# A change to a kernel

A Trainium2 kernel in Tile. Each change is traced through the code before it is run; then its result is given, and at the end why.

## The inputs

From the reference program:

~~~python
D_MODEL = 1024
BATCH = 1
SEQ = 1024
DEPTH = 1
GRID_W = 64
CTX_LEN = 256
N_HEADS = 8
HEAD_DIM = 64
ATTN_W = N_HEADS * HEAD_DIM
WIN_ROWS_MAX = 8
WIN_COLS = 16
FOURIER_GROUPS = 4
FOURIER_GROUP_DIM = 64
FOURIER_W = FOURIER_GROUPS * FOURIER_GROUP_DIM
CONV_W = 256
CONV_K = 31
N_BRANCHES = 3
NORM_EPS = 1e-6
IN_SIZES = (ATTN_W,) * 4 + (FOURIER_W,) * 2 + (CONV_W,) * 3 + (D_MODEL,) * N_BRANCHES
IN_W = sum(IN_SIZES)
kernel_name = 'hybrid_natten_fourier_conformer_prefix_block'
_drawn_inputs = setup_inputs
def setup_inputs(seed: int = 0) -> dict:
    key = jax.random.key(seed)
    ks = jax.random.split(key, 20)
    def nrm(k, shape, s):
        return jax.random.normal(k, shape, jnp.float32) * s
    return {
        'x': nrm(ks[0], (BATCH, SEQ, D_MODEL), 1.0),
        'c': nrm(ks[1], (BATCH, D_MODEL), 1.0),
        'ctx': nrm(ks[2], (BATCH, CTX_LEN, D_MODEL), 1.0),
        'c_ctx': nrm(ks[3], (D_MODEL,), 1.0),
        'w_mod': nrm(ks[4], (DEPTH, D_MODEL, 3 * D_MODEL), 0.5 * D_MODEL ** -0.5),
        'b_mod': nrm(ks[5], (DEPTH, 3 * D_MODEL), 0.01),
        'g_pre': 1.0 + nrm(ks[6], (DEPTH, D_MODEL), 0.02),
        'g_post': 1.0 + nrm(ks[7], (DEPTH, D_MODEL), 0.02),
        'w_in': nrm(ks[8], (DEPTH, D_MODEL, IN_W), D_MODEL ** -0.5),
        'rpb': nrm(ks[9], (DEPTH, N_HEADS, 2 * WIN_ROWS_MAX - 1, 2 * WIN_COLS - 1), 0.5),
        'w_four': nrm(ks[10], (DEPTH, FOURIER_W, FOURIER_W), FOURIER_W ** -0.5),
        'conv_dw': nrm(ks[11], (DEPTH, CONV_K, CONV_W), CONV_K ** -0.5),
        'conv_db': nrm(ks[12], (DEPTH, CONV_W), 0.01),
        'conv_ln_g': 1.0 + nrm(ks[13], (DEPTH, CONV_W), 0.02),
        'conv_ln_b': nrm(ks[14], (DEPTH, CONV_W), 0.01),
        'w_pw': nrm(ks[15], (DEPTH, CONV_W, CONV_W), CONV_W ** -0.5),
        'p_attn': nrm(ks[16], (DEPTH, ATTN_W, D_MODEL), ATTN_W ** -0.5),
        'p_four': nrm(ks[17], (DEPTH, FOURIER_W, D_MODEL), FOURIER_W ** -0.5),
        'p_conv': nrm(ks[18], (DEPTH, CONV_W, D_MODEL), CONV_W ** -0.5),
        'w_out': nrm(ks[19], (DEPTH, D_MODEL, D_MODEL), D_MODEL ** -0.5),
    }
def setup_inputs(seed=0):
    import zlib
    import numpy as np
    out = dict(_drawn_inputs(seed))
    spreads = {}
    factors = {'b_mod': 5.172,
     'g_pre': 6.523,
     'g_post': 25.982,
     'rpb': 5.323,
     'conv_db': 50.985,
     'conv_ln_g': 39.654,
     'conv_ln_b': 64.0}
    for name, (base, spread) in spreads.items():
        noise = np.random.default_rng([zlib.crc32(name.encode()), seed]).standard_normal(out[name].shape)
        drawn = base * np.exp(spread * noise) if base else spread * noise
        out[name] = jnp.asarray(drawn.astype(out[name].dtype))
    for name, factor in factors.items():
        out[name] = (out[name] * factor).astype(out[name].dtype)
    return out
~~~

## The kernel

This version passes the check below. Parts that the changes do not touch are left out, as marked.

~~~python
import math
from contextlib import ExitStack
import numpy as np
import concourse.bass as bass
import concourse.tile as tile
from concourse import mybir
from concourse._compat import with_exitstack
from concourse.masks import make_identity
F32 = mybir.dt.float32
F32R = mybir.dt.float32r
BF16 = mybir.dt.bfloat16
AF = mybir.ActivationFunctionType
ALU = mybir.AluOpType
PSUM = bass.MemoryType.PSUM
DRAM = bass.MemoryType.DRAM
P = 128
D = 1024
T = 1024
TC = 256
KT = D // P
EPS = 1e-6
OFF = 1.0e30
BIG = 3.0e38
GW = 64
ROWS = T // GW
CONV_K = 31
PADL = CONV_K // 2
RPB_R0 = 5
RPB_ROWS = 26
RPB_PITCH = 32
# ... lines 31 to 33 left out
COL_BSH, COL_BSC, COL_GPRE, COL_C, COL_DB, COL_LG, COL_LB, COL_DW = 0, 8, 16, 24, 40, 42, 44, 46
NCOL = COL_DW + 2 * CONV_K
def dap(ap, offset, dims):
    return bass.AP(tensor=ap.tensor, offset=ap.offset + offset, ap=dims)
def f32(ap):
    return ap.bitcast(F32)
@with_exitstack
def block_kernel(ctx: ExitStack, tc: tile.TileContext, x, ctxt, wmodp, wgate,
# ... lines 42 to 44 left out
    def after(later, earlier):
        tc.add_manual_dep(later.ins, earlier.ins.name,
                          mybir.DependencyInfo(mybir.DependencyClass.NoSync, mybir.DependencyReason.DATA),
                          reason="issue order")
    def pools(stack, **kw):
        return stack.enter_context(tc.tile_pool(reuse_waits="tile", **kw))
    dpool = ctx.enter_context(tc.tile_pool(name="dpool", bufs=1, space=DRAM))
    vd = dpool.tile([T + TC, D], F32, name="vd")
    fcd = dpool.tile([8, P, T], F32, name="fcd")
    thd = dpool.tile([16, P, T], F32, name="thd")
    wsd = dpool.tile([8, P, 1024], F32, name="wsd")
    cst = ctx.enter_context(tc.tile_pool(name="cst", bufs=1))
    wp = ctx.enter_context(tc.tile_pool(name="wp", bufs=2))
    hstack = ctx.enter_context(ExitStack())
    hp = pools(hstack, name="hp", bufs=1)
    colt = cst.tile([P, NCOL], F32, name="colt")
    sp.dma_start(colt, cols)
    ident = cst.tile([P, P], F32, name="ident")
    make_identity(nc, ident)
    mhalf = cst.tile([P, 1], F32, name="mhalf")
    pool.memset(mhalf, -0.5)
    ones = cst.tile([P, P], F32, name="ones")
    pool.memset(ones, 1.0)
    hb = cst.tile([P, 4], F32, name="hb")
    dve.tensor_scalar(out=hb, in0=colt[:, COL_LG:COL_LG + 4], scalar1=0.5, scalar2=None, op0=ALU.mult)
    hh = [hp.tile([P, T], F32R, tag=f"hh{k}", name=f"hh{k}") for k in range(KT)]
    hl = [hp.tile([P, T], F32R, tag=f"hl{k}", name=f"hl{k}") for k in range(KT)]
    def split(src, hi, lo, lo_eng=None):
        return act.copy(hi, src), (lo_eng or pool).tensor_tensor(out=lo, in0=src, in1=f32(hi), op=ALU.subtract)
    wq = []
    held = []
    state = {"raw": 0, "spl": 0, "grain": 2}
    def wreq(ap, k, n, parts=1, lo=None):
        wq.append([ap, k, n, None, None, None, parts, lo])
        return len(wq) - 1
    def emit_raw(i):
        while state["raw"] <= min(i, len(wq) - 1):
            e = wq[state["raw"]]
            t = wp.tile([P, e[1], e[2]], F32, tag="raw", bufs=2, name=f"raw{state['raw']}")
            sp.dma_start(t, e[0])
            e[3] = t
            state["raw"] += 1
    def emit_split(i):
        while state["spl"] <= min(i, len(wq) - 1):
# ... lines 89 to 94 left out
            e[4] = wp.tile([P, e[1], e[2]], F32R, tag="whi", name=f"whi{j}")
            e[5] = wp.tile([P, e[1], e[2]], F32R, tag="wlo", name=f"wlo{j}")
# ... lines 97 to 103 left out
    def wget(i):
        emit_split(i)
        emit_raw(i + 1)
        emit_split(i + 1)
        emit_raw(i + 2)
        return wq[i][4], wq[i][5]
    def wcol(c0, parts=1):
        return wreq(w_in[:, c0:c0 + P].rearrange("(k p) c -> p k c", p=P), KT, P, parts)
    def mm3(ps, wh, wl, mh, ml, start, stop, **kw):
        pe.matmul(ps, wh, mh, start=start, stop=False, **kw)
        pe.matmul(ps, wh, ml, start=False, stop=False, **kw)
        pe.matmul(ps, wl, mh, start=False, stop=stop, **kw)
    def tokens_half(pm, wh, wl, half):
        ps = pm.tile([P, 512], F32, tag="m", name="ps")
        s = slice(half * 512, half * 512 + 512)
        for k in range(KT):
            mm3(ps, wh[:, k], wl[:, k], hh[k][:, s], hl[k][:, s], k == 0, k == KT - 1)
            if (k + 1) % state["grain"] == 0 and k < KT - 1:
                yield None
        yield ps
    def run(gen):
        ps = None
        for v in gen:
            if v is not None:
                ps = v
        return ps
    def wv(ch, kk):
        return wreq(w_in[kk * 512:(kk + 1) * 512, V0 + ch * 256:V0 + ch * 256 + 256]
                    .rearrange("(k p) c -> p k c", p=P), 4, 256, 2, [pool,dve])
    def wdft(m, ch):
        return wreq(m[:, ch * 256:(ch + 1) * 256].rearrange("(k p) c -> p k c", p=P), 4, 256, 2, None)
# ... lines 135 to 152 left out
    i_p = [0] * 8
    plan = [["s0", "q1"], ["k2", "q2"], ["k3", "q3"], ["g2", "g3"]]
    for what in sum(plan, []) + ["s1"]:
        n = int(what[1])
# ... lines 157 to 181 left out
    H = (slice(0, 512), slice(512, 1024))
    def wide(tag, name):
        return wp.tile([P, KT, P], F32, tag=tag, name=name).rearrange("p k c -> p (k c)")
    sct = p0.tile([P, KT, 32], F32, name="sct")
    pool.memset(sct, 0.0)
    cth2 = p0.tile([P, 2 * KT], F32, name="cth2")
# ... lines 188 to 192 left out
    sel = p0.tile([P, 2], F32, name="sel")
# ... lines 194 to 200 left out
    mods = [cst.tile([P, 2, KT], F32, name=f"mods{v}") for v in range(2)]
    sv, av, svc, avc = mods[0][:, 0], mods[0][:, 1], mods[1][:, 0], mods[1][:, 1]
    def mod_load(a):
        for kk in range(KT // 2):
            t = wts[a, kk] = pz.tile([P, D], F32, tag="wmod", name="wt", bufs=8)
            sp.dma_start(t, wmodp[(a * KT // 2 + kk) * P:(a * KT // 2 + kk + 1) * P, :])
    def mod_rows(a):
        mps[a] = (ps0.tile([P, 512], F32, tag="c2_1", name="mps", bufs=1) if a < 2 else
                  pst0.tile([P, 512], F32, tag="tp", name="mps"))
        for k in range(KT):
            j = 32 * (k % 4)
            pe.matmul(mps[a][j:j + 32], sct[:, k], wts[a, k // 2][:, k % 2 * 512:k % 2 * 512 + 512],
                      start=k < 4, stop=k >= 4)
        r = mrow[a] = p0.tile([P, 512], F32, tag="mrow", name="mrow", bufs=1)
        act.copy(r, mps[a])
    def mod_cols(a):
        r = mrow[a]
        ps = pst0.tile([P, 4, 2], F32, tag="tp", name="mc")
        for q in range(4):
            pe.matmul(ps[:, q], r[:, q * P:(q + 1) * P], sel, start=True, stop=True)
        ks = slice(2 * a, 2 * a + 2)
        for v in range(2):
            dve.tensor_tensor(out=mods[v][:, :, ks], in0=ps.rearrange("p (s q) v -> p s q v", s=2)[:, :, :, v],
                              in1=colt[:, 0:2 * KT].rearrange("p (s k) -> p s k", s=2)[:, :, ks], op=ALU.add)
            dve.tensor_tensor(out=mods[v][:, 1, ks], in0=mods[v][:, 1, ks],
                              in1=colt[:, COL_GPRE + 2 * a:COL_GPRE + 2 * a + 2], op=ALU.mult)
    def norm_load(src, i, pl):
        xt = pl.tile([P, D], F32, tag=f"x{i}", name=f"x{i}")
        sp.dma_start(xt, src[i * P:(i + 1) * P, :])
        return xt
    def norm_scale(xt, pl, jp, jtag, eng=None):
        jk = jp.tile([P, D], F32, tag=jtag, name="sq", bufs=1)
        ms = pl.tile([P, 1], F32, tag="ms", name="ms", bufs=3)
# ... lines 234 to 236 left out
        else:
            ss = pl.tile([P, 1], F32, tag="ss", name="ss", bufs=3)
            act.activation(jk, xt, AF.Square, accum_out=ss)
            dve.tensor_scalar(out=ms, in0=ss, scalar1=1.0 / D, scalar2=EPS, op0=ALU.mult, op1=ALU.add)
        rs = pl.tile([P, 1], F32, tag="rs", name="rs", bufs=3)
# ... lines 242 to 246 left out
    def w0_load(k):
        w0[k] = [pz.tile([P, 384], F32, tag="w0r", name="wr", bufs=4)]
        sp.dma_start(w0[k][0], w_in[k * P:(k + 1) * P, CA0:CA0 + 384])
    def w0_split(k, lo=None):
        w0[k] += [pz.tile([P, 384], F32R, tag=f"w0{x}", name=f"w0{x}", bufs=4) for x in "hl"]
        split(*w0[k], lo)
    xT = {}
    def turn_bank(k, h):
        tag = {2: "c0_1", 3: "c1_1", 4: "c0_0", 5: "c1_0", 6: "c0_1", 7: "c1_1"}.get(k) if h == 0 else None
        return (ps0.tile([P, 512], F32, tag=tag, name="tp", bufs=1) if tag else
                pst0.tile([P, 512], F32, tag="tp", name="tp"))
    def turn_out(k, tp, eng):
        xT[k, 0] = p0.tile([P, 512], F32, name=f"xT{k}")
        if eng is act:
            act.copy(xT[k, 0], tp)
        else:
            dve.tensor_copy(xT[k, 0], tp)
    def turn(k, h, eng=None):
        tp = turn_bank(k, h)
        for i in range(4):
            pe.transpose(tp[:, i * P:(i + 1) * P], xts[h * 4 + i][:, k * P:(k + 1) * P], ident)
        if h == 0:
            turn_out(k, tp, eng)
        else:
            xT[k, h] = tp
            h_part(k, h)
    def h_part(k, h):
        src, t = xT[k, h], pz.tile([P, 512], F32, tag="h32", name="h32", bufs=3)
        act.activation(hh[k][:, H[h]], src, AF.Identity, scale=av[:, k:k + 1], bias=sv[:, k:k + 1])
        dve.tensor_scalar(out=t, in0=src, scalar1=av[:, k:k + 1], scalar2=sv[:, k:k + 1], op0=ALU.mult, op1=ALU.add)
        dve.tensor_tensor(out=hl[k][:, H[h]], in0=t, in1=f32(hh[k][:, H[h]]), op=ALU.subtract)
    def c_part(k, h):
        _, wh, wl = w0[k]
        if k == 0:
            for c in range(3):
                c_ps[c][h] = ps0.tile([P, 512], F32, tag=f"c{c}_{h}", name=f"c{c}_{h}", bufs=1)
# ... lines 283 to 290 left out
    def scales(i, eng=None):
        return norm_scale(xts[i], p0, p0 if eng is None else pz, "sq" if eng is None else "junk", eng)
# ... lines 293 to 388 left out
    UE, UW = 529, 1060
    u = [cv.tile([P, UW], F32, name=f"u{c}") for c in range(2)]
    cacc = [cva.tile([P, T + 2], F32, name=f"cacc{c}") for c in range(2)]
# ... lines 392 to 395 left out
    def glu(c, h, ca, cb):
        th = gt.tile([P, 512], F32, tag="gth", name="th")
        act.activation(th, cb, AF.Tanh, scale=0.5)
        dst = u[c].rearrange("p (r x) -> p r x", r=2)[:, :, 7 + 256 * h:263 + 256 * h]
        th, ca = (v.rearrange("p (x r) -> p r x", r=2) for v in (th, ca))
        dve.scalar_tensor_tensor(out=dst, in0=th, scalar=1.0, in1=ca, op0=ALU.add, op1=ALU.mult)
    dwt = colt[:, COL_DW:COL_DW + 2 * CONV_K]
    dve.tensor_scalar(out=dwt, in0=dwt, scalar1=0.5, scalar2=None, op0=ALU.mult)
    def wk(c, k):
        return dwt[:, c * CONV_K + k:c * CONV_K + k + 1]
    wsum2 = cv.tile([P, 2, 16], F32, name="wsum2")
# ... lines 407 to 410 left out
    cb_ = cv.tile([P, 512], F32, name="cb_")
    def fir(acc, src, ws, n, first=None):
        for k, w in enumerate(ws):
            v = src[:, k:k + n]
            if k > 0:
                tc.keep_in_program_order(dve.scalar_tensor_tensor(
                    out=acc, in0=v, scalar=w, in1=acc, op0=ALU.mult, op1=ALU.add))
            elif first is None:
                after(dve.tensor_scalar(out=acc, in0=v, scalar1=w, scalar2=None, op0=ALU.mult), ctx_scaled[-1])
            else:
                dve.scalar_tensor_tensor(out=acc, in0=v, scalar=w, in1=first, op0=ALU.mult, op1=ALU.subtract)
            yield
# ... lines 423 to 426 left out
        yield from fir(pa, ue, [wk(c, k) for k in range(0, CONV_K, 2)], 513)
        yield from fir(cb_, uo, [wk(c, k) for k in range(1, CONV_K, 2)], 512)
# ... lines 429 to 437 left out
    ca1 = [cv.tile([P, 512], F32, name=f"ca1{h}") for h in range(2)]
# ... lines 439 to 441 left out
    def conv_all():
        for c in range(2):
            yield from conv_gen(c)
    conv = conv_all()
    def taps(n):
        for _ in range(n):
            next(conv, None)
# ... lines 449 to 452 left out
    kctx = [kcp.tile([P, 2, TC], F32R, name=f"kctx{p}") for p in range(4)]
    bx = ExitStack()
    hcp = pools(bx, name="hcp", bufs=1)
    ch_ = [hcp.tile([P, TC], F32R, name=f"ch{k}") for k in range(KT)]
    cl_ = [hcp.tile([P, TC], F32R, name=f"cl{k}") for k in range(KT)]
    yf = [hcp.tile([P, T], F32, name=f"yf{m}") for m in range(2)]
    fa = pools(bx, name="fa", bufs=1)
    uts = [fa.tile([P, T], F32, tag=f"fold{c}", name=f"ut{c}") for c in range(2)]
# ... lines 461 to 465 left out
    def defer(n, f):
        if now[0] is None:
            f()
        else:
            later.append((now[0] + n, f))
    def put_k(dst, ps, s):
        for h_, (a, b) in enumerate(((0, 64), (64, 0))):
            act.activation(dst[a:a + 64, h_, s], ps[a:a + 64], AF.Copy, scale=-0.125)
            def low(h_=h_, a=a, b=b):
                dve.scalar_tensor_tensor(out=dst[b:b + 64, h_, s], in0=ps[a:a + 64], scalar=-0.125,
                                         in1=f32(dst[a:a + 64, h_, s]), op0=ALU.mult, op1=ALU.subtract)
            defer(1 + h_, low)
    def gate_tile(wi, pmx, tmp, pre, post):
        wh, wl = wget(wi)
        for h in range(2):
# ... lines 481 to 483 left out
            th = tmp.tile([P, 512], F32, tag="gth", name="th")
            act.activation(th, ps, AF.Tanh, scale=0.5)
            s = slice(h * 512, h * 512 + 512)
            def gate(th=th, ps=ps, s=s):
                dve.scalar_tensor_tensor(out=th, in0=th, scalar=1.0, in1=ps, op0=ALU.add, op1=ALU.mult)
                pool.tensor_tensor(out=post(s), in0=pre(s), in1=th, op=ALU.mult)
            defer(1, gate)
            yield
    def col_tile(wi, use):
        wh, wl = wget(wi)
        for h in range(2):
            for v in tokens_half(pm, wh, wl, h):
                if v is not None:
                    use(h, v)
                yield
    vcount = []
    def vtag():
        vcount.append(0)
        i = len(vcount) % 4
        return {"tag": "vs", "bufs": 2} if i < 2 else {"tag": ("e32", "o32")[i - 2], "bufs": 1}
    def value_part(ch, wi, tiles):
        wh, wl = wget(i_v[ch][wi])
        for t in range(10):
# ... lines 507 to 515 left out
            if wi == 1 and t % 2 == 1:
                for i in range(2):
                    vs = hb2["p"].tile([P, 2, 4, 64], F32R, **vtag(), name="vs")
# ... lines 519 to 523 left out
    def context_keys(p):
        wh, wl = wget(i_kc[p])
        ps = pm.tile([P, 256], F32, tag="m", name="ps")
        for k in range(KT):
            mm3(ps, wh[:, k], wl[:, k], ch_[k], cl_[k], k == 0, k == KT - 1)
            if k == 3:
                yield
        put_k(kctx[p], ps, slice(0, TC))
        yield
    def dft_part(ch, i, eo):
        wh, wl = wget(i_dft[ch][i])
        eo.append(pm.tile([P, 2, 256], F32, tag="m", name="eo"))
# ... lines 536 to 542 left out
        for m in range(2):
            pse, pso = eo[0][:, m], eo[1][:, m]
            es = b2.tile([P, 256], F32, tag="es", name="es")
# ... lines 546 to 554 left out
    def put_th(row):
        def use(h, v):
            th = gt.tile([P, 512], F32, tag="gth", name="th")
            act.activation(th, v, AF.Tanh, scale=0.5)
            sp.dma_start(thd[row][:, h * 512:h * 512 + 512], th)
        return use
    hb2 = {}
    def main_b():
# ... lines 563 to 565 left out
        for what in border:
            n = int(what[1])
            if what[0] == "v":
                if what[2] == "0":
                    tiles = [pm.tile([P, 2, 256], F32, tag="m", name="ps") for _ in range(5)]
# ... lines 571 to 583 left out
    def adv(n):
        for _ in range(n):
            next(main, None)
            tap["acc"] += tap["rate"]
            while tap["acc"] >= 1.0:
                tap["acc"] -= 1.0
                taps(1)
# ... lines 591 to 596 left out
    for k in range(KT):
        adv(1)
        tp = pt_.tile([P, 256], F32, tag="t", name="tp")
        for i in range(2):
            pe.transpose(tp[:, i * P:(i + 1) * P], cts[i][:, k * P:(k + 1) * P], ident)
        h32 = cz.tile([P, 256], F32, tag="h32", name="h32")
# ... lines 603 to 609 left out
    def half_load(src, shape, tag, bp, b2, rtag=None):
        r = b2.tile(shape, F32, tag=rtag or f"cr{tag}", name=f"r_{tag}", bufs=2 if rtag else 1)
        sp.dma_start(r, src)
        hi = bp.tile(shape, F32R, name=f"h_{tag}")
        lo = bp.tile(shape, F32R, name=f"l_{tag}")
        split(r, hi, lo)
        return hi, lo
# ... lines 617 to 619 left out
    ef, of, alt = [], [], []
    def fold(c):
        ut = uts[c]
        e32 = b2.tile([P, 512], F32, tag="e32", name="e32", bufs=1)
        o32 = b2.tile([P, 512], F32, tag="o32", name="o32", bufs=1)
# ... lines 625 to 629 left out
        eh, el = bp.tile([P, 512], F32R, name=f"eh{c}"), bp.tile([P, 512], F32R, name=f"el{c}")
        oh, ol = bp.tile([P, 512], F32R, name=f"oh{c}"), bp.tile([P, 512], F32R, name=f"ol{c}")
# ... lines 632 to 635 left out
    def fold_alt(c):
        ut = uts[c]
        df = b2.tile([P, 512], F32, tag="e32", name="df", bufs=1)
        a32 = b2.tile([P, 2], F32, tag="a32", name="a32")
        pool.tensor_copy(a32[:, 0:1], ut[:, 512:513])
        dve.tensor_tensor(out=df, in0=ut[:, 0:T:2], in1=ut[:, 1:T:2], op=ALU.subtract)
        dve.tensor_reduce(out=a32[:, 1:2], in_=df, axis=mybir.AxisListType.X, op=ALU.add)
        ah, al = bp.tile([P, 2], F32R, name=f"ah{c}"), bp.tile([P, 2], F32R, name=f"al{c}")
        split(a32, ah, al)
        alt.append((ah, al))
# ... lines 646 to 650 left out
    for si, (bh_, bl_) in enumerate(((bch, bcl), (bsh, bsl))):
        for k in range(2):
            ps = pt_.tile([P, 256], F32, tag="t", name="ps")
            mm3(ps, bh_, bl_, wfh[:, k], wfl[:, k], True, True)
            hi = fa.tile([P, 256], F32R, name=f"wch{si}{k}")
            lo = fa.tile([P, 256], F32R, name=f"wcl{si}{k}")
# ... lines 657 to 660 left out
    for si, (f, nm) in enumerate(((ef, "a"), (of, "b"))):
        fh = fa.tile([P, 4, 256], F32R, tag="fold0" if si else "foldbh", name=f"{nm}h")
        fl = fa.tile([P, 4, 256], F32R, tag="fold1" if si else "foldbl", name=f"{nm}l")
        for n in range(4):
            ps = pt_.tile([P, 256], F32, tag="t", name="ps")
# ... lines 666 to 674 left out
    for m in range(2):
        ps = pt_.tile([P, 2], F32, tag="t", name="ps")
# ... lines 677 to 679 left out
        ed = bp.tile([P, 3], F32, name=f"ed{m}")
# ... lines 681 to 699 left out
    WJ = (24, 32, 32, 24)
    CJ = (0, 8, 24, 40)
    MJ = (0, 1, 1, 2)
    mk = a1.tile([P, 6, 384], BF16, name="mk")
    pool.dma_start(mk, masks)
    raws = {}
    def bias_base(p, a, h_, ty):
        t = a1.tile([P, 12, 32], F32, tag=f"braw{h_}{ty}", name="braw")
        off = (2 * p + h_) * RPB_ROWS * RPB_PITCH + (RPB_R0 - 4 * a) * RPB_PITCH - 8 * ty
        sp.dma_start(t.rearrange("p a b -> p (a b)"),
                     dap(rpbp, off, [[RPB_PITCH, 8], [1, 16], [1, 384]]))
        raws[h_, ty] = t
# ... lines 712 to 715 left out
    def k_tile(p):
        kst = a1.tile([P, 2, T], F32R, tag="kst", name="kst", bufs=2)
        wh, wl = wget(i_k[p])
        for h in range(2):
            for v in tokens_half(pm, wh, wl, h):
                if v is not None:
                    put_k(kst, v, slice(h * 512, h * 512 + 512))
                yield
        kv[p] = [kst, [], None]
    def q_tile(p):
        wh, wl = wget(i_q[p])
        for h in range(2):
            qd = a1.tile([P, 2, 2, 4, P], F32R, tag="qd", name="qd", bufs=3)
# ... lines 729 to 733 left out
                def dst(q0, hl_, h_, qd=qd):
                    return qd[q0:q0 + 64, hl_, h_, :, ::-1].rearrange("p j (r c) -> p j r c", r=8)
                def high(h_, src=src, dst=dst):
                    act.copy(dst(64 * h_, 0, h_), src[h_])
                def low(h_, src=src, dst=dst, qd=qd):
                    a, b = 64 * h_, 64 - 64 * h_
                    dve.tensor_tensor(out=dst(a, 1, h_), in0=src[h_], in1=f32(dst(a, 0, h_)), op=ALU.subtract)
                    sp.dma_start(f32(qd[b:b + 64, :, h_]), f32(qd[a:a + 64, :, h_]))
# ... lines 742 to 747 left out
        vc = a1.tile([P, 2, 256], F32R, tag="vc", name="vc", bufs=2)
# ... lines 749 to 753 left out
    def main_l():
        yield from k_tile(0)
        yield from q_tile(0)
        yield from k_tile(1)
# ... lines 758 to 763 left out
    omat = bp.tile([P, P], F32R, name="omat")
    act.activation(omat, ones, AF.Copy, scale=1.0 / 256.0)
    yc = [bp.tile([P, T], F32, name=f"yc{m}") for m in range(2)]
    vs8 = bp.tile([P, 8], F32, name="vs8")
    halves = [slice(h * 514, h * 514 + 512) for h in range(2)]
    def split_ln(src):
        hi = b2.tile([P, 512], F32R, tag="lnh", name="hi", bufs=4)
        lo = b2.tile([P, 512], F32R, tag="lnl", name="lo", bufs=4)
        split(src, hi, lo, dve)
        return hi, lo
    def pair_sum(v0, v1):
        t = b2.tile([P, 512], F32, tag="lnt", name="t")
        dve.tensor_tensor(out=t, in0=v0, in1=v1, op=ALU.add)
        return split_ln(t)
    cs = [pair_sum(cacc[0][:, s], cacc[1][:, s]) for s in halves]
    sqs = []
    for h, s in enumerate(halves):
        adv((1, 1)[h])
        mean = psw.tile([P, 512], F32, tag="sw", name="mean")
# ... lines 783 to 785 left out
        for c in range(2):
            dve.tensor_tensor(out=cacc[c][:, s], in0=cacc[c][:, s], in1=mean, op=ALU.subtract)
            tq.append(b2.tile([P, 512], F32, tag="lnq", name="t"))
            act.activation(tq[c], cacc[c][:, s], AF.Square)
        sqs.append(pair_sum(*tq))
    rs8 = bp.tile([P, 8], F32, name="rs8")
    dgs = []
    for h in range(2):
        adv((2, 2)[h])
        pv_ = psc.tile([P, 4, 2], F32, tag="sc", name="pv_")
# ... lines 796 to 802 left out
        dg = b2.tile([P, 4, P], F32, tag="lnt", name="dg")
# ... lines 804 to 807 left out
    for h in range(2):
        adv((2, 1)[h])
        rsb.append(psw.tile([P, 512], F32, tag="sw", name="rsb"))
        pe.matmul(rsb[h], ones, dgs[h], start=True, stop=True)
    zz = []
    for h, s in enumerate(halves):
        zz.append([])
        for c in range(2):
            z = cacc[c][:, s]
            dve.tensor_tensor(out=z, in0=z, in1=rsb[h], op=ALU.mult)
            th = b2.tile([P, 512], F32, tag="lnt", name="th")
# ... lines 819 to 823 left out
    for h, s in enumerate(halves):
        adv((4, 2)[h])
        for m in range(2):
            ms = slice(m * P, (m + 1) * P)
            ps = psw.tile([P, 512], F32, tag="sw", name="ps")
# ... lines 829 to 838 left out
    scf = psc.tile([P, 3, 512], F32, name="scb").rearrange("p a b -> p (a b)")
    ao_stack = ExitStack()
    aop = pools(ao_stack, name="aop", bufs=1, side="right")
    attn = [aop.tile([P, T], F32, tag="attn", name="attn0", bufs=2)]
    ag = pools(ats, name="ag", bufs=2)
    a2 = pools(ats, name="a2", bufs=2)
    def s_tile(d):
        wh, wl = wget(i_s[d][2])
        for h in range(2):
            for v in tokens_half(pm, wh, wl, h):
                if v is not None:
                    th = ag.tile([P, 512], F32, tag="gth", name="th")
                    act.activation(th, v, AF.Tanh, scale=0.5)
                    sp.dma_start(thd[d][:, h * 512:h * 512 + 512], th)
                yield
    th3 = []
    def ga_tile(p):
        if p == 3:
            wh, wl = wget(i_ga[p])
            for h in range(2):
# ... lines 859 to 861 left out
                th = a2.tile([P, 512], F32, tag="th3", name="th3")
# ... lines 863 to 870 left out
    FILL = {"k": k_tile, "q": q_tile, "s": s_tile, "g": ga_tile}
    live = {}
    biases = [a2.tile([P, 640], F32, name=f"bias{h_}", bufs=1) for h_ in range(2)]
# ... lines 874 to 876 left out
    FULL = (lambda n: slice(384 - n, 640), lambda n: slice(0, TC + n))
    WIN = (lambda n: 0, lambda n: TC)
    CTX = (lambda n: n, lambda n: 0)
    def bias_add(p, a, j, h_):
        W = WJ[j]
        n = 12 * W
        dst = biases[h_][:, WB0[h_](n)].rearrange("p (r w) -> p r w", w=W)
        pool.tensor_tensor(out=dst, in0=mk[:, a * 3 + MJ[j], 0:n].rearrange("p (r w) -> p r w", w=W),
                           in1=raws[h_, min(j, 1)][:, :, 0:W], op=ALU.subtract)
        if j % 3 == 0 and (p, a) != (3, 1):
            bias_base(p + a, 1 - a, h_, j // 3)
    def scores(p, a, j, h_):
        kst, qds, vc = kv[p]
        W, C = WJ[j], CJ[j]
        n = 12 * W
        r0 = 4 * a
        if h_ == 0:
            vt = a2.tile([P, 3, 256], F32R, tag="vt", name="vt", bufs=3)
# ... lines 895 to 908 left out
    def exps(p, a, j, h_):
        n = 12 * WJ[j]
        pr = a2.tile([P, n + TC], F32, tag="pr", name="pr", bufs=3)
        mn = a2.tile([P, 1], F32, tag="mn", name="mn", bufs=3)
        sc = scf[:, 512 - n:512 + TC] if h_ == 0 else scf[:, 512 + TC:1024 + n]
        dve.tensor_tensor_reduce(out=pr, in0=sc, in1=biases[h_][:, FULL[h_](n)], scale=1.0, scalar=BIG,
                                 op0=ALU.add, op1=ALU.min, accum_out=mn)
        live["pr", p, a, j, h_] = pr, mn
    def expo(p, a, j, h_):
        pr, mn = live["pr", p, a, j, h_]
        sums = a2.tile([P, 1], F32, tag="sums", name="sums", bufs=3)
        act.activation(pr, pr, AF.Exp, scale=-1.0, bias=mn, accum_out=sums)
        live["pr", p, a, j, h_] = pr, sums
    def norm(p, a, j, h_):
        pr, sums = live["pr", p, a, j, h_]
        rc = a2.tile([P, 1], F32, tag="rc", name="rc", bufs=3)
        dve.reciprocal(rc, sums)
        dve.tensor_scalar(out=pr, in0=pr, scalar1=rc, scalar2=None, op0=ALU.mult)
    def bands(j):
        return ((P, 0, 5),) if WJ[j] == 32 else ((4 * WJ[j], 0, 3), (P, 3, 5))
    def turn(p, a, j, h_):
        n, kw = 12 * WJ[j], 4 * WJ[j]
        pr, _ = live.pop(("pr", p, a, j, h_))
        tp = ppt.tile([P, 8, P], F32, tag="tp", name="tp")
        for b in range(5):
            w0, c0 = WIN[h_](n), CTX[h_](n)
            src = pr[:, w0 + b * kw:w0 + (b + 1) * kw] if b < 3 else pr[:, c0 + (b - 3) * P:c0 + (b - 2) * P]
            pe.transpose(tp[0:(kw if b < 3 else P), b], src, ident)
        live["tp", p, a, j, h_] = tp
    def turn_hi(p, a, j, h_):
        tp = live.pop(("tp", p, a, j, h_))
        pt = a2.tile([P, 5, 2, P], F32R, tag="pt", name="pt")
        for q, b0, b1 in bands(j):
            act.copy(pt[0:q, b0:b1, 0], tp[0:q, b0:b1])
        live["pt", p, a, j, h_] = pt, tp
    def turn_lo(p, a, j, h_):
        pt, tp = live["pt", p, a, j, h_]
        for q, b0, b1 in bands(j):
            dve.tensor_tensor(out=pt[0:q, b0:b1, 1], in0=tp[0:q, b0:b1], in1=f32(pt[0:q, b0:b1, 0]),
                              op=ALU.subtract)
    def weighted(p, a, j, h_):
        vc = kv[p][2]
        kw = 4 * WJ[j]
        vt, (pt, _) = live["vt", p, a, j], live.pop(("pt", p, a, j, h_))
        if h_ == 0:
            live["pv"] = ppv.tile([P, 2, 2, P], F32, tag="pv", name="pv")
        o = live["pv"][:, h_].rearrange("p a b -> p (a b)")
        for b in range(5):
            vv = vt[0:kw, b, h_ * P:(h_ + 1) * P] if b < 3 else vc[:, b - 3, h_ * P:(h_ + 1) * P]
            mv = pt[0:(kw if b < 3 else P), b].rearrange("p a b -> p (a b)")
            pe.matmul(o, vv, mv, start=(b == 0), stop=(b == 4))
        live["o", p, a, j, h_] = o
    def swap(p, a, j, h_):
        if h_ == 0:
            live["t"] = (a2.tile([P, 256], F32, tag="pvs", name="s_"), a2.tile([P, 256], F32, tag="pvt", name="t_"))
        lo_, hi_ = ((64, 0), (0, 64))[h_]
        act.copy(live["t"][0][hi_:hi_ + 64], live["o", p, a, j, h_][lo_:lo_ + 64])
    def join(p, a, j, h_):
        s_, t_ = live["t"]
        o = live.pop(("o", p, a, j, h_))
        hi_ = (0, 64)[h_]
        dve.tensor_tensor(out=t_[hi_:hi_ + 64], in0=o[hi_:hi_ + 64], in1=s_[hi_:hi_ + 64], op=ALU.add)
        if h_ == 0:
            return
        dst = attn[p].rearrange("p (r c) -> p r c", c=GW)[:, 8 * a:8 * a + 8, 16 * j:16 * j + 16]
        pool.tensor_tensor(out=dst, in0=t_[:, 0:P][:, ::-1].rearrange("p (r c) -> p r c", c=16),
                           in1=t_[:, P:2 * P][:, ::-1].rearrange("p (r c) -> p r c", c=16), op=ALU.add)
# ... lines 976 to 978 left out
    def fill_pair(p):
        for what in plan[p]:
            yield from FILL[what[0]](int(what[1]))
    units = [(p, a, j, h_) for p in range(4) for a in range(2) for j in range(4) for h_ in range(2)]
    NU = len(units)
# ... lines 984 to 987 left out
    for i in range(NU + 4):
        n = i % 16
        if n == 0:
            for _ in cur:
                pass
            if i < NU:
                cur, left = fill_pair(i // 16), 16 * len(plan[i // 16])
                if i > 0:
                    attn.append(aop.tile([P, T], F32, tag="attn", name=f"attn{i // 16}", bufs=2))
# ... lines 997 to 1001 left out
        def at(lag, f):
            if 0 <= i - lag < NU:
                f(*units[i - lag])
# ... lines 1005 to 1034 left out
    mgt = [mp.tile([P, 4, T], F32, name=f"mg{i}") for i in range(2)]
# ... lines 1036 to 1040 left out
    d2 = pools(d2s, name="d2", bufs=5)
    def tmp(name):
        return d2.tile([P, 512], F32, tag="tmp", name=name)
    def slot(i, name):
        return gp.tile([P, T], F32R, tag=f"g{i}", name=name)
# ... lines 1046 to 1052 left out
    MG = (6, 5, 4, 7, 3, 2, 1, 0)
    ts = {}
    def parts(k):
        return [[f32(v) for v in bop[i][k]] for i in ((1, 1), 1, (2, 1), (2, 2))]
    def h_sums(k):
        (b11, l11), (b12, l12), _, (b22, l22) = parts(k)
        for n in (1, 2, 3, 0):
            i = 4 * k + (n - 1) % 4
            ts[n, k] = mg[MG[i // 2]][:, H[i % 2]]
        t0, t1, t2, t3 = (ts[n, k] for n in range(4))
        dve.tensor_tensor(out=t0, in0=b12, in1=l12, op=ALU.add)
        dve.tensor_tensor(out=t2, in0=b22, in1=l22, op=ALU.add)
        dve.tensor_tensor(out=t1, in0=t0, in1=b11, op=ALU.subtract)
        dve.tensor_tensor(out=t1, in0=t1, in1=l11, op=ALU.subtract)
        dve.tensor_tensor(out=t3, in0=t2, in1=t0, op=ALU.subtract)
        dve.tensor_tensor(out=t2, in0=t2, in1=t1, op=ALU.subtract)
    def h_last(k):
        b21, l21 = parts(k)[2]
        t2 = ts[4, k] = ts[2, k]
        dve.tensor_tensor(out=t2, in0=b21, in1=t2, op=ALU.subtract)
        dve.tensor_tensor(out=t2, in0=t2, in1=l21, op=ALU.add)
    def h_split(n, *ks):
        for k in ks:
            split(ts[n, k], *bop[n][k], dve)
    ops = {}
    NP = len(pairs)
    def wtile(nm):
        return [wp.tile([P, KT, P], F32R, tag=t, name=nm) for t in ("whi", "wlo")]
    def put(n, name, src, hl_, j):
        dst = [v[:, 4 * j:4 * j + 4] for v in hl_]
        split(src, *dst, dve)
        ops[n, name] = dst
    def blocks(n):
        if n >= NP:
            c0, c1 = ((n - NP + 4 * i) * P for i in range(2))
            return (mgt[0][:, :, c0:c0 + P], mgt[1][:, :, c0:c0 + P],
                    mgt[0][:, :, c1:c1 + P], mgt[1][:, :, c1:c1 + P])
        r0, r1 = (wq[i][3] for i in pairs[n][2])
        return r0[:, 0:4], r0[:, 4:8], r1[:, 0:4], r1[:, 4:8]
    def prep_a(n):
        if n < NP:
            emit_raw(pairs[n][2][1])
        a11, a12, _, _ = blocks(n)
        c0 = wtile(f"c0{n}")
        put(n, "a11", a11, c0, 0)
        put(n, "a12", a12, c0, 1)
    def wsum(n, i):
        a11, a12, a21, a22 = blocks(n)
        i0, i1, op = ((a21, a22, ALU.add), (ops.get((n, 0)), a11, ALU.subtract), (a11, a21, ALU.subtract),
                      (a12, ops.get((n, 1)), ALU.subtract))[i]
        t = swp.tile([P, 512], F32, tag="sw", name=f"w{i}")
        t = t.rearrange("p (k c) -> p k c", k=4)
        dve.tensor_tensor(out=t, in0=i0, in1=i1, op=op)
        ops[n, i] = t
    def prep_b(n, which=(0, 1)):
        if (n, "c1") not in ops:
            ops[n, "c1"] = [slot(12 + i, f"c1{n}").rearrange("p (k c) -> p k c", k=8) for i in range(2)]
        for i in which:
            put(n, f"s{i + 1}", ops[n, i], ops[n, "c1"], i)
    def prep_c(n, which=(0, 1)):
        if (n, "c2") not in ops:
            ops[n, "c2"] = wtile(f"c2{n}")
        for i in which:
            put(n, f"s{3 + i}", ops[n, 2 + i], ops[n, "c2"], i)
    def prep_d(n):
        c3 = (slot(15 if n == 1 else 14, f"c3{n}") if n < NP else hp.tile([P, T], F32R, tag="hh7", name=f"c3{n}"))
        c3 = c3.rearrange("p (k c) -> p k c", k=8)
        c3 = c3[:, 0:4], c3[:, 4:8]
        put(n, "a22", blocks(n)[3], c3, 0)
    def raws(n):
        emit_raw(pairs[n - 1][2][1] + 2)
    def product(ps, n, a, b, start):
        ah, al = ops[n, a]
        for k in range(4):
            mm3(ps, ah[:, k], al[:, k], *(bop if n < NP else wop)[b][k], start and k == 0, k == 3, skip_group_check=True)
    def bank(name):
        return pm.tile([P, 512], F32, tag="m", name=name)
    def snap(n, ps, eng, name):
        t = tmp(name) if n < NP else d3.tile([P, 512], F32, name=name, **(dict(tag="tmp", bufs=2) if name == "s5" else dict(tag="c")))
        if eng is act:
            act.copy(t, ps)
        else:
            dve.tensor_copy(t, ps)
        return t
    def emit_th(row, h, src):
        th = d2.tile([P, 512], F32, tag="th", name="th", bufs=2)
        act.activation(th, src, AF.Tanh, scale=0.5)
        sp.dma_start(row[:, H[h]], th)
    def emit_gate(n, i, h, src):
        if n >= NP:
            pend.append((n, i, h, src))
            return
        kind, d, _ = pairs[n]
        s = H[h]
        if kind == "a":
            act.activation(mg[d + i][:, s], src, AF.Tanh, scale=0.5)
        elif kind == "s":
            emit_th(thd[d + i], h, src)
        else:
            th = d2.tile([P, 512], F32, tag="th", name="th", bufs=2)
            act.activation(th, src, AF.Tanh, scale=0.5)
            dve.scalar_tensor_tensor(out=th, in0=th, scalar=1.0, in1=src, op0=ALU.add, op1=ALU.mult)
            pool.tensor_tensor(out=mg[d + i][:, s], in0=mg[d + i][:, s], in1=th, op=ALU.mult)
            sp.dma_start(fcd[d + i][:, s], mg[d + i][:, s])
    def add(eng, a, b):
        eng.tensor_tensor(out=a, in0=a, in1=b, op=ALU.add)
        return a
    px = {}
    pend = []
    def step(n, what):
        if what == "p1":
            px[n, "x"] = bank("x")
            product(px[n, "x"], n, "a11", (1, 1), True)
            px[n, "s1"] = snap(n, px[n, "x"], act, "s1")
        elif what == "p2":
            px[n, "y"] = bank("y")
            product(px[n, "y"], n, "a12", (2, 1), True)
        elif what == "g2":
            emit_gate(n, 0, 0, add(dve, px[n, "s1"], px[n, "y"]))
        elif what == "p5":
            px[n, "z"] = bank("z")
            product(px[n, "z"], n, "s1", 1, True)
            if n > 0:
                px[n, "s5"] = snap(n, px[n, "z"], act, "s5")
        elif what == "p6":
            product(px[n, "x"], n, "s2", 2, False)
            px[n, "s2"] = snap(n, px[n, "x"], dve, "u2")
        elif what == "p7":
            product(px[n, "x"], n, "s3", 3, False)
            px[n, "u3"] = snap(n, px[n, "x"], dve, "u3")
        elif what == "g7":
            if n == 0:
                px[n, "s5"] = snap(n, px[n, "z"], act, "s5")
            emit_gate(n, 1, 1, add(dve, *(px[n, v] for v in (("s5", "u3") if n < NP else ("u3", "s5")))))
        elif what == "p3":
            if n == 0:
                px[n, "v"] = bank("v")
                product(px[n, "v"], n, "s4", (2, 2), True)
            else:
                product(px[n, "z"], n, "s4", (2, 2), False)
        elif what == "g3":
            t = add(dve, px[n, "s2"], px[n, "z"])
            if n == 0:
                t = add(dve, t, px[n, "v"])
            emit_gate(n, 0, 1, t)
        elif what == "p4":
            if n < NP:
                px[n, "w"] = bank("w")
                product(px[n, "w"], n, "a22", 4, True)
            else:
                product(px[n, "x"], n, "a22", 4, False)
                emit_gate(n, 1, 0, px[n, "x"])
        elif what == "g4":
            emit_gate(n, 1, 0, add(dve, px[n, "u3"], px[n, "w"]))
    allman = ExitStack()
    allman.enter_context(tc.manual_schedule(engines={
        mybir.EngineType.PE, mybir.EngineType.Activation, mybir.EngineType.DVE, mybir.EngineType.Pool,
        mybir.EngineType.SP}))
    def reg(i, h):
        emit_th(thd[12 + i], h, run(tokens_half(pm, *wf[i], h)))
    state["lo"] = dve
    emit_split(i_f[0])
    h_sums(0)
    h_sums(1)
    wf = [wget(w) for w in i_f]
    del state["lo"]
    reg(0, 1)
    h_sums(2)
    reg(0, 0)
    prep_a(0)
    h_sums(3)
    reg(1, 1)
    for i in (0, 1, 3, 2):
        wsum(0, i)
    h_split(2, 0, 1)
    reg(1, 0)
    prep_c(0, (1,))
    prep_d(0)
    raws(1)
    order = [8, 9, 10, 11, 14, 15, 0, 1, 2, 3, 12, 13, 4, 5, 6, 7]
    gh, gl = [], []
    def stack_load():
        for k in range(8):
            for t, s in zip((hh, hl), H):
                sp.dma_start(f32(t[k][:, H[0]]), fcd[k][:, s])
    def stack_in(*ks):
        for k in ks:
            gh.append(slot(order[2 * k], f"gh{k}"))
            gl.append(slot(order[2 * k + 1], f"gl{k}"))
        for t, s in zip((hh, hl), H):
            for k in ks:
                split(f32(t[k][:, H[0]]), gh[k][:, s], gl[k][:, s], dve)
    def go(n, *what):
        for w in what:
            step(n, w)
    go(0, "p1", "p2")
    h_split(2, 2, 3)
    prep_b(0, (1,))
    go(0, "p3")
    prep_a(1)
    h_split(1, 0, 1, 2, 3)
    prep_b(0, (0,))
    prep_c(0, (0,))
    go(1, "p1", "p2")
    go(0, "g2")
    h_split(3, 0, 1)
    go(0, "p6")
    h_split(3, 2, 3)
    wsum(1, 0)
    wsum(1, 1)
    go(0, "p5")
    prep_b(1, (1, 0))
    go(0, "p7")
    wsum(1, 2)
    wsum(1, 3)
    prep_d(1)
    raws(2)
    go(1, "p6", "g2")
    prep_c(1)
    prep_a(2)
    h_last(0)
    go(1, "p5")
    wsum(2, 0)
    wsum(2, 1)
    h_last(1)
    go(0, "g3")
    go(1, "p7")
    prep_b(2, (1, 0))
    go(0, "g7")
    go(1, "p3")
    h_split(4, 0, 1)
    go(2, "p1", "p2")
    go(1, "g3")
    h_last(2)
    h_last(3)
    go(1, "g7")
    h_split(4, 2, 3)
    for r in (6, 7, 4, 5, 0, 1):
        sp.dma_start(mg[r], fcd[r])
    go(2, "p6", "g2")
    wsum(2, 2)
    wsum(2, 3)
    go(2, "p5")
    prep_c(2)
    go(0, "p4")
    prep_d(2)
    raws(3)
    go(0, "g4")
    go(1, "p4", "g4")
    go(2, "p7")
    prep_a(3)
    go(2, "p4", "g7", "g4")
    for i in range(4):
        wsum(3, i)
    prep_d(3)
    prep_b(3)
    raws(4)
    go(2, "p3", "g3")
    prep_c(3)
    for n in range(3, NP):
        more = n + 1 < NP
        go(n, "p1", "p2", "g2")
        if more:
            prep_a(n + 1)
            wsum(n + 1, 0)
            wsum(n + 1, 1)
        else:
            stack_load()
        go(n, "p4")
        if more:
            prep_d(n + 1)
        else:
            stack_in(0, 1, 2)
        go(n, "p6")
        if more:
            wsum(n + 1, 2)
            wsum(n + 1, 3)
            raws(n + 2)
        else:
            stack_in(3)
            state["lo"] = dve
            emit_split(i_p[0])
        go(n, "p5")
        if more:
            prep_b(n + 1)
        else:
            stack_in(4)
        go(n, "p7", "g7", "g4")
        if not more:
            stack_in(5)
        go(n, "p3", "g3")
        if more:
            prep_c(n + 1)
    stack_in(6, 7)
    hslot = [f"h{c}{k}" for k in range(KT) for c in "hl"]
    def hw(i, name):
        return hp.tile([P, T], F32, tag=hslot[i], name=name)
    wr = {}
    def load_blocks(j):
        for b in range(4):
            wr[b, j] = hw(2 * b + j, f"wr{b}{j}")
            r0 = (b // 2) * 512 + j * 256
            sp.dma_start(wr[b, j].rearrange("p (k c) -> p k c", k=2),
                         w_out[r0:r0 + 256, (b % 2) * 512:(b % 2) * 512 + 512].rearrange("(k p) c -> p k c", p=P))
    def wt(n, j, eng):
        i0, i1 = ((1, 0), (3, 4), (3, 1), (2, 5))[n]
        wr[4 + n, j] = wr[1, j] if n == 2 else hw((8, 10, None, 6)[n] + j, f"wt{n}{j}")
        eng.tensor_tensor(out=wr[4 + n, j], in0=wr[i0, j], in1=wr[i1, j], op=ALU.subtract)
    def wstore(n):
        for j in range(2):
            sp.dma_start(wsd[2 * n + j], wr[4 + n, j])
    WB = (0, 2, 4, 5, 6, 3, 7)
    WK = ((1, 1), (2, 1), 1, 2, 3, (2, 2), 4)
    WD = ((2, 3), (6, 7), (0, 1), (10, 11), (4, 5), (12, 13), (8, 9),
          (4, 5), (6, 7), (0, 1), (2, 3), (8, 9), (10, 11), (14, 15))
    WL = {8: 8, 9: 9, 10: 10, 11: 11, 12: 14}
    wop = {k: [None] * 4 for k in WK}
    wld = {}
    def wload(i):
        b, j = WB[i // 2], i % 2
        r0 = (b // 2) * 512 + j * 256
        t = wld[i] = (gp.tile([P, T], F32, tag=f"g{WL[i]}", name=f"wl{i}") if i in WL else
                      wp.tile([P, T], F32, tag="raw", name=f"wl{i}", bufs=2))
        sp.dma_start(t.rearrange("p (k c) -> p k c", k=2),
                     w_out[r0:r0 + 256, (b % 2) * 512:(b % 2) * 512 + 512].rearrange("(k p) c -> p k c", p=P)
                     if b < 4 else wsd[2 * (b - 4) + j].rearrange("p (k c) -> p k c", k=2))
    def wsplit(i, lo=None):
        b, j = WB[i // 2], i % 2
        v = [hp.tile([P, T], F32R, tag=hslot[t], name=f"wo{i}") if i < 7 else slot(t, f"wo{i}") for t in WD[i]]
        split(wld[i] if i in wld else wr[b, j], *v, lo or dve)
        for k in range(2):
            wop[WK[i // 2]][2 * j + k] = tuple(t[:, H[k]] for t in v)
    csil = cst.tile([P, KT], F32, name="csil")
    cth = cst.tile([P, KT], F32, name="cth")
    gacc = hw(14, "gacc")
    gate = {}
    gws, grow = {}, []
    def gw_load(k):
        if k < 8:
            t = gws[k] = hw((12, 13, 15)[k % 3], "gw")
            sp.dma_start(t, wgate[k * P:(k + 1) * P, :])
    def gate_rows(k):
        if k == 0:
            act.activation(cth, colt[:, COL_C:COL_C + KT], AF.Tanh, scale=0.5)
            dve.scalar_tensor_tensor(out=csil, in0=cth, scalar=1.0, in1=colt[:, COL_C:COL_C + KT],
                                     op0=ALU.add, op1=ALU.mult)
            dve.tensor_scalar(out=gacc, in0=gws[0], scalar1=csil[:, 0:1], scalar2=None, op0=ALU.mult)
        else:
            dve.scalar_tensor_tensor(out=gacc, in0=gws[k], scalar=csil[:, k:k + 1], in1=gacc,
                                     op0=ALU.mult, op1=ALU.add)
            if k > 0:
                gw_load(k + 2)
    def grow_load():
        for i in range(2):
            grow.append(hw(12 + i, "grow"))
            sp.dma_start(grow[i], dap(rows2, i * D, [[0, P], [1, D]]))
    def gate_end():
        ggb = gate["ggb"] = hw(15, "ggb")
        for s in H:
            ps = bank("ps")
            pe.matmul(ps, ones, gacc[:, s], start=True, stop=True)
            dve.scalar_tensor_tensor(out=ggb[:, s], in0=ps, scalar=0.5, in1=grow[0][:, s], op0=ALU.mult, op1=ALU.add)
            pool.tensor_tensor(out=ggb[:, s], in0=ggb[:, s], in1=grow[1][:, s], op=ALU.mult)
    thq = {}
    def th_load(d):
        for h in range(2):
            for b in (1, 2):
                t = thq[d, b, h] = tmp("th") if b == 1 else swp.tile([P, 512], F32, tag="sw", name="th")
                sp.dma_start(t, thd[d + 8 * (b == 1)][:, H[h]])
# ... lines 1422 to 1436 left out
    def side(d, h):
# ... lines 1438 to 1466 left out
        if (d, h) == (7, 0):
            wload(7)
            c0 = wtile("c0o")
            put(NP, "a11", mgt[0][:, :, 0:P], c0, 0)
            put(NP, "a12", mgt[1][:, :, 0:P], c0, 1)
            wsum(NP, 2)
        for i in WS.get((d, h), ()):
            wsplit(i)
    WS = {(4, 0): (0,), (4, 1): (1,), (5, 0): (2,), (5, 1): (3,), (6, 0): (4,), (6, 1): (5,), (7, 0): (6,)}
# ... lines 1476 to 1482 left out
    ssum = cst.tile([P, 16], F32, name="ssum")
    yrow, vrow = {}, {}
    def flush():
        while pend:
            emit_out(*pend.pop(0))
    xts = {}
    def x_load(n):
        for i in range(2):
            t = xts[n, i] = wp.tile([P, D], F32, tag="raw", name="xt", bufs=2)
            r = (n - NP + 4 * i) * P
            sp.dma_start(t, x[r:r + P, :])
    def emit_out(n, i, h, src):
        t = n - NP + 4 * i
        ggb = gate["ggb"]
        first = (t, 1 - h) not in yrow
        ss = ssum[:, 2 * t + h:2 * t + h + 1]
        sq = d3.tile([P, 512], F32, tag="tmp", name="sq", bufs=2)
        act.activation(sq, src, AF.Square, accum_out=ss)
        if first:
            v = vrow[t] = d3.tile([P, 1], F32, tag="v", name="v", bufs=4)
# ... lines 1503 to 1507 left out
        if (i, h) == (1, 0):
            y = yrow[t, h] = d3.tile([P, 512], F32, tag="c", name="y")
            dve.tensor_tensor(out=y, in0=src, in1=ggb[:, H[h]], op=ALU.mult)
        elif (n, i, h) == (NP + 3, 0, 1):
            y = yrow[t, h] = swp.tile([P, 512], F32, tag="sw", name="y")
# ... lines 1513 to 1520 left out
        rs = d3.tile([P, 1], F32, tag="rs", name="rs", bufs=2)
        pool.tensor_tensor(out=rs, in0=v, in1=mhalf, op=ALU.pow)
        xt = xts[n, i]
        for s, y in ((H[v], yrow[t, v]) for v in (1 - h, h)):
            dve.scalar_tensor_tensor(out=xt[:, s], in0=y, scalar=rs, in1=xt[:, s], op0=ALU.mult, op1=ALU.add)
            sp.dma_start(out[t * P:(t + 1) * P, s], xt[:, s])
    n = NP
    wsum(n, 0)
    go(n, "p1")
    prep_b(n, (0,))
    wsum(n, 1)
    wsplit(7)
    prep_b(n, (1,))
    go(n, "p2", "g2")
    wsplit(8)
    go(n, "p5")
# ... lines 1537 to 1550 left out
    prep_a(n + 1)
    go(n, "p3", "g3")
    wsum(n + 1, 2)
    prep_b(n + 1)
    wsum(n + 1, 3)
    flush()
    go(n, "g7")
    go(n, "p4")
    prep_c(n + 1)
    go(n + 1, "p1")
    prep_d(n + 1)
    for n in range(NP + 1, NP + 4):
        more = n + 1 < NP + 4
        go(n, "p2", "p6", "g2")
        flush()
        x_load(n)
        if more:
            prep_a(n + 1)
            wsum(n + 1, 0)
# ... lines 1570 to 1572 left out
        flush()
        if more:
            prep_b(n + 1)
            wsum(n + 1, 2)
            wsum(n + 1, 3)
        go(n, "g7")
        if more:
            go(n, "p3", "g3")
            prep_c(n + 1)
        else:
            flush()
            go(n, "p3", "g3")
        flush()
        go(n, "p4")
        if more:
            prep_d(n + 1)
            go(n + 1, "p1")
        else:
            flush()
# ... lines 1592 to 1595 left out
def _masks():
    m = np.full((P, 6, 384), OFF, np.float32)
    for a in range(2):
        for jt, (j, W, C) in enumerate(((0, 24, 0), (1, 32, 8), (3, 24, 40))):
            v = m[:, a * 3 + jt, :12 * W].reshape(8, 16, 12, W)
            for r in range(8):
                rs = min(max(8 * a + r - 4, 0), ROWS - 8) - 4 * a
                for c in range(16):
                    cs = min(max(16 * j + c - 8, 0), GW - 16) - C
                    v[7 - r, 15 - c, rs:rs + 8, cs:cs + 16] = 0.0
    return m
def _constants():
    n = np.arange(512)
    ph = 2.0 * np.pi * ((n[:, None] * n[None, :]) % 1024) / 1024.0
    d = np.arange(64)
    pd = 2.0 * np.pi * ((d[:, None] * d[None, :]) % 64) / 64.0
    bc, bs = np.zeros((P, P)), np.zeros((P, P))
    for i in range(2):
        s = slice(64 * i, 64 * i + 64)
        bc[s, s], bs[s, s] = np.cos(pd) / 256.0, np.sin(pd) / 256.0
    return [a.astype(np.float32) for a in (bc, bs, np.cos(ph), np.sin(ph))]
def kernel(**inputs):
# ... lines 1618 to 1620 left out
    def col(v, n):
        return v.reshape(n, P).T
# ... lines 1623 to 1641 left out
    for name, a in arrays.items():
        a = np.ascontiguousarray(a)
        feed[f"in_{name}_dram"] = a
        aps.append(nc.dram_tensor(f"in_{name}_dram", a.shape, mybir.dt.from_np(a.dtype), kind="ExternalInput").ap())
    o = nc.dram_tensor("out_0_dram", (T, D), F32, kind="ExternalOutput").ap()
# ... lines 1647 to 1651 left out
~~~

## The check

Each version is built for the chip and then run in the instruction-level simulator with its race detector on. The run must end, and the outputs must be finite and agree with the reference within bounds. A version can fail by a data race, a semaphore race, a deadlock, NaN or inf, wrong values, a read of memory that it has not written, or a refusal by the build. The simulator fills memory that was never written with NaN and refuses most reads of bytes that still belong to an earlier tile. Tile gives a tile its slot at its first write; tiles of one tag take their slots in the order in which the code first writes them, while other ready work may be reordered; a deadlock over slots is found when the kernel is built.

## Change 1, to the kernel above

~~~diff
--- before.py
+++ after.py
@@ -1176,7 +1176,7 @@
                 px[n, "s5"] = snap(n, px[n, "z"], act, "s5")
         elif what == "p6":
             product(px[n, "x"], n, "s2", 2, False)
-            px[n, "s2"] = snap(n, px[n, "x"], dve, "u2")
+            px[n, "s2"] = snap(n, px[n, "x"], dve if n < NP else act, "u2")
         elif what == "p7":
             product(px[n, "x"], n, "s3", 3, False)
             px[n, "u3"] = snap(n, px[n, "x"], dve, "u3")
@@ -1256,6 +1256,7 @@
     go(1, "p1", "p2")
     go(0, "g2")
     h_split(3, 0, 1)
+    h_last(0)
     go(0, "p6")
     h_split(3, 2, 3)
     wsum(1, 0)
@@ -1268,25 +1269,24 @@
     prep_d(1)
     raws(2)
     go(1, "p6", "g2")
+    h_last(1)
     prep_c(1)
     prep_a(2)
-    h_last(0)
     go(1, "p5")
     wsum(2, 0)
     wsum(2, 1)
-    h_last(1)
     go(0, "g3")
+    h_last(2)
     go(1, "p7")
     prep_b(2, (1, 0))
-    go(0, "g7")
     go(1, "p3")
-    h_split(4, 0, 1)
     go(2, "p1", "p2")
     go(1, "g3")
-    h_last(2)
+    h_split(4, 0, 1)
     h_last(3)
+    go(0, "g7")
+    h_split(4, 2, 3)
     go(1, "g7")
-    h_split(4, 2, 3)
     for r in (6, 7, 4, 5, 0, 1):
         sp.dma_start(mg[r], fcd[r])
     go(2, "p6", "g2")
@@ -1307,11 +1307,13 @@
     prep_d(3)
     prep_b(3)
     raws(4)
-    go(2, "p3", "g3")
+    go(2, "p3")
+    go(3, "p1")
+    go(2, "g3")
     prep_c(3)
     for n in range(3, NP):
         more = n + 1 < NP
-        go(n, "p1", "p2", "g2")
+        go(n, "p2", "g2")
         if more:
             prep_a(n + 1)
             wsum(n + 1, 0)
@@ -1340,7 +1342,10 @@
         go(n, "p7", "g7", "g4")
         if not more:
             stack_in(5)
-        go(n, "p3", "g3")
+        go(n, "p3")
+        if more:
+            go(n + 1, "p1")
+        go(n, "g3")
         if more:
             prep_c(n + 1)
     stack_in(6, 7)
~~~

### Trace

1. The hunks, in order.
 - Hunk 1, `"p6"`: for `n >= NP` the snapshot `u2` moves from DVE to ACT. It touches bank `x` and a `d3` tile of tag "c".
 - Hunk 2: `h_last(0)` moves up, to before `go(0, "p6")`. It touches `ts[2,0]` in an `mg` tile.
 - Hunk 3: `h_last(1)` and `h_last(2)` move. `go(0,"g7")` moves down past pair 2's `p1`,`p2` and `g3` of pair 1. `h_split(4,0,1)` moves behind that `g3`, and `h_split(4,2,3)` moves ahead of `go(1,"g7")`. These touch `mg`, `bop[4]`, "m" banks and "tmp" slots.
 - Hunk 4: `p1` of pair 3 goes between `p3` and `g3` of pair 2, and the loop head drops `p1`.
 - Hunk 5: `p1` of pair n+1 goes between `p3` and `g3` of pair n.

2. Hunk 1: is the operand legal, and is the bank protected? `snap` takes the branch `if eng is act: act.copy(t, ps)`. The bank is fp32 and `t` is an fp32 SBUF tile; ScalarE may read PSUM. The next write of the bank is `product(px[n, "x"], n, "s3", 3, False)`, which adds to it. It must wait for the copy. The tile is the same object as before, so the read-then-write dependency between ACT and PE is tracked. The Trainium skill (PSUM) warns that two engines on one bank and quadrant collide; tracking by bank orders this pair. The later DVE `add` into `px[n,"s2"]` is a tracked dependency too. The tag and the order of its writes do not change.

3. Hunk 2: does `h_last(0)` damage a value still needed? It does `t2 = b21 - t2`, then `t2 + l21`, in place on `ts[2,0]`. The readers of the old value are the last two lines of `h_sums(0)`, one of which writes it and one of which (`t3 = t2 - t0`) runs before, and `h_split(2, 0, 1)`. All of these are issued before `go(0, "p1", "p2")`. `h_split(3,0,1)` reads `ts[3,0]`, a different half. The old sum is therefore finished with.

4. Is `b21` still intact at the earlier and later places? It is `bop[(2,1)]`, the same operand `p2` uses for every pair, including pairs after the changed area, so no split may destroy it. The storage lines of `bop` are left out (1046 to 1052). The splits issued between the old and new places of the moved calls are `h_split(3,2,3)` and `h_split(4,0,1)`. Neither names (2,1), and p2 of pair 2 and of pair 3 and up reads (2,1) after both.

5. Where the scratch values lie: `MG = (6,5,4,7,3,2,1,0)` and `i = 4k + (n-1)%4`. For k=0, ts1 and ts2 are `mg[6]` halves 0 and 1, and ts3 and t0 are `mg[5]`. For k=1: `mg[4]` and `mg[7]`. For k=2: `mg[3]` and `mg[2]`. For k=3: `mg[1]` and `mg[0]`. So ts4 is half 1 of `mg[6]`, `mg[4]`, `mg[3]`, `mg[1]`.

6. Can a moved gate overwrite a ts value before its split? A gate writes `mg[d+i]` only for kinds "a" and the final else; kind "s" goes to `thd`. The table `pairs` is left out, so the kind of pairs 0 and 1 is inferred. Suppose pair 0 were "a". `g2` writes half 0 of `mg[d]` before `h_split(3,2,3)`, and in the old order `g3` writes half 1 of `mg[d]` before `h_split(4,...)`. d=6 and d=4 destroy ts4; d=0 and d=2 destroy ts3 of k=3 and k=2. For pair 1 with d=2, the old `g7` writes `mg[3]` half 1 before the old `h_split(4,2,3)`, destroying ts4 of k=2. The else kind multiplies by `mg` contents that are only loaded after `g7(1)`. The other rows are reloaded from `fcd` afterwards. Only the "s" kind is consistent with a passing kernel, and it does not write `mg`.

7. Does each split of 4 have its value? New order: `h_last(0)`, `h_last(1)`, `h_last(2)`, `h_split(4,0,1)`, `h_last(3)`, `go(0,"g7")`, `h_split(4,2,3)`. The key `ts[4,k]` is set by `h_last(k)` for each k before its split. The first reader of `bop[4]` is `go(0,"p4")`, further down. The `fcd` loads into `mg` follow all splits and are ordered by reads of the same tiles.

8. "tmp" slots (`bufs=5`) in the new order. After p1(0) and p1(1): s1_0, s1_1. g2(0) frees s1_0. p6(0) and p7(0): s1_1, u2_0, u3_0. p6(1) makes 4; g2(1) leaves 3. p5(1) adds s5_1: 4. g3(0) frees u2_0: 3. p7(1) adds u3_1: 4. p1(2) adds s1_2: 5, namely u3_0, u2_1, s5_1, u3_1, s1_2. Does the next one overflow? g3(1) comes first and frees u2_1: 4. g7(0) then takes s5_0: exactly 5, and it is freed by its tanh and store chain. g7(1) frees s5_1, leaving u3_0, u3_1, s1_2. Then u2_2 makes 4. Had `g7(0)` preceded `g3(1)`, a sixth would have been asked for; it does not.

9. Would a strictly rotating slot choice break this? In the old order the ninth tile s1_2 would meet u3_0 at slot 3, which lives until g4(0), so rotation is excluded by the passing version.

10. Banks of tag "m". The delayed z0 stays until `snap(n, px[n, "z"], act, "s5")` in g7(0). Live at p2(2): z0, z1, x2, y2, four. The unchanged earlier stretch holds x0, v0, x1, y1, z0, five. z0 still holds the bare p5 product, because for n == 0 `p3` goes to bank v; s5 has the same value.

11. Hunks 4 and 5: operands of the hoisted `p1`. p1(3) reads `ops[3,"a11"]`, made by `prep_a(3)` before `go(2, "p4", "g7", "g4")`. In the loop, `prep_a(n + 1)` runs before `go(n,"p4")` when `more`, so `a11` exists by the hoisted call. The first trip n=3 has p1 done; middle trips get it from the previous one; the last trip gets it from `n + 1 < NP`, and no p1 is lost or doubled. `go(NP,"p1")` stays separate.

12. Slots there: at the hoist, "tmp" holds u2_n and s1_(n+1), and banks are z_n and the new x: two each. Tags whi/wlo (two): c0_(n+1) and c2_n are live; `prep_c(n + 1)` comes after p3(n), which frees c2_n. Fresh banks mean that p1 writes only its own bank, so z_n keeps its sum for the DVE read in g3.

13. Deadlock across engines: every wait in the moved code points to an instruction earlier in program order (ACT s1 on PE p1, DVE g3 on PE p3, SP stores on ACT), and slots suffice, so no cycle forms. `stack_load` still follows both p1 and p2 of the last pair and overwrites `hh` under tracked reads; p1 being earlier only loosens this.

14. Weighing: no fault follows from the printed lines. The riskiest new access is the s5_0 write in the delayed g7(0), at exactly five "tmp" slots; `go(1, "g3")` before it closes that. The unseen `pairs` and `bop` lines leave a small remainder. The forecast is that the version passes.

Verdict before the run: it passes the check (chance of passing: 90 in 100).

### Result

The version passed the check. It also gave the right result on a Trainium2 chip.

## Why change 1 passed

A near version deadlocked:

~~~text
DeadlockException: Deadlock detected!
Tile s5_6149 (needed by I-6150, InstTensorCopy from kernel.py::1133) is waiting for a slot of tag 'tmp' of pool 'd2' (bufs=5); all of that tag's slots are held by s1_6130, s5_6072, u2_6039, u3_6014, u3_6097.
If the tiles on a line above must be live at the same time, raise bufs= for their tag or give some of them another tag.
  line 1652, in kernel: with tile.TileContext(nc) as tc:
~~~

From that version to this one:

~~~diff
--- before.py
+++ after.py
@@ -1282,8 +1282,8 @@
     go(1, "p3")
     go(2, "p1", "p2")
+    go(1, "g3")
     h_split(4, 0, 1)
+    h_last(3)
     go(0, "g7")
-    h_last(3)
-    go(1, "g3")
     h_split(4, 2, 3)
     go(1, "g7")
~~~

The delicate place is tag "tmp" of pool `d2` (`bufs=5`). After `go(2, "p1", "p2")` five tiles are live: u3 of pair 0 (for `g4`), u2, s5 and u3 of pair 1, and s1 of pair 2. The delayed `go(0, "g7")` snapshots a new s5 for pair 0 and needs a slot. `go(1, "g3")` stands before it. Its `add(dve, px[n, "s2"], px[n, "z"])` and the gate that follows are the last uses of pair 1's u2, so four remain and s5 is the fifth. The gate after g7's add then frees it.

The near version puts `go(0, "g7")` before `go(1, "g3")`. Its message names exactly s1, s5, u2 and two u3 as holders while an s5 waits. The u2 can be released only by `g3`, whose DVE add stands behind g7's add in the manual order, and that add needs the missing s5. The rule comes from the code (`bufs=5`, `manual_schedule`) and the message: a tile needs a free slot at its first write, and work that would free one must not stand behind it.

The other new accesses hold too. Each `h_last(k)` precedes its `h_split(4, ...)`, and `prep_a(n + 1)` precedes the hoisted `p1`.

The trace in hindsight. The forecast was right, and step 8 decided it: its count of five, the release by `go(1, "g3")` and the sixth tile predicted for the other order match the five holders in the message. One detail of step 8 is false: s5_0 "is freed by its tanh and store chain". The store reads `th` or an `mg` row, never the "tmp" tile, so the last use of s5_0 is an ACT tanh or, in the final branch, the DVE gate; the count is unaffected. Steps 9, 10 and 12 recount correctly. Step 4 is false in two details: in the new order `go(2, "p1", "p2")` stands before `h_split(4, 0, 1)`, so of the p2 products only those of pair 3 and later read (2,1) after both splits, and the splits inside `prep_a`, `prep_b`, `prep_c` and `prep_d` also lie between the old and new places; they fill weight operands, not `bop`. Step 6 infers the pair kinds from the left-out `pairs`, and step 4 rests on the left-out `bop` lines; the correct result supports both without showing them.

To carry over. When a step that allocates a tile is delayed under a manual schedule, list the live tiles of its tag at the new place against `bufs`, and check that the step releasing a slot is issued before the allocation.
